# A change to a kernel

A Trainium2 kernel in raw Bass. Each change is traced through the code before it is run; then its result is given, and at the end why.

## The inputs

From the reference program:

~~~python
D_MODEL = 1024
BATCH = 1
SEQ = 256
DEPTH = 2
A_HEADS = 8
A_HEAD_DIM = 64
A_LATENT = 128
IDX_HEADS = 8
IDX_DIM = 32
TOPK_MAX = 256
Q_BLOCK = 128
R_HEADS = 4
R_DK = 128
R_DV = 128
R_CHUNK = 128
CONV_WIDTH = 31
P_HEADS = 8
P_NKEYS = 128
P_EXPERTS = P_NKEYS * P_NKEYS
P_QDIM = 256
P_TOPK = 16
P_TOKEN_BLOCK = 128
EPS = 1e-6
IN_SIZES = (A_HEADS * A_HEAD_DIM,
            A_LATENT,
            IDX_HEADS * IDX_DIM,
            IDX_DIM,
            IDX_HEADS,
            R_HEADS * R_DK,
            R_HEADS * R_DK,
            R_HEADS * R_DV,
            R_HEADS * R_DV)
W_IN_COLS = sum(IN_SIZES)
MIX_WIDTH = A_HEADS * A_HEAD_DIM + R_HEADS * R_DV
kernel_name = 'hybrid_dsa_retention_conformer_peer'
_drawn_inputs = setup_inputs
def setup_inputs(seed: int = 0) -> dict:
    key = jax.random.key(seed)
    ks = iter(jax.random.split(key, 32))
    n_even = (DEPTH + 1) // 2
    n_odd = DEPTH // 2
    D = D_MODEL
    def nrm(shape, scale):
        return jax.random.normal(next(ks), shape, jnp.float32) * scale
    def gain(shape):
        return 1.0 + nrm(shape, 0.01)
    return {
        'x': nrm((BATCH, SEQ, D), 1.0),
        'mix_norm_e': gain((n_even, D)),
        'w_in': nrm((n_even, D, W_IN_COLS), D ** -0.5),
        'kv_norm': gain((n_even, A_LATENT)),
        'w_uk': nrm((n_even, A_HEADS, A_LATENT, A_HEAD_DIM), A_HEAD_DIM ** -0.5),
        'w_uv': nrm((n_even, A_HEADS, A_LATENT, A_HEAD_DIM), A_LATENT ** -0.5),
        'w_o': nrm((n_even, MIX_WIDTH, D), MIX_WIDTH ** -0.5),
        'mix_norm_o': gain((n_odd, D)),
        'conv_w1': nrm((n_odd, D, 2 * D), D ** -0.5),
        'conv_b1': nrm((n_odd, 2 * D), 0.01),
        'conv_dw': nrm((n_odd, CONV_WIDTH, D), CONV_WIDTH ** -0.5),
        'conv_dw_b': nrm((n_odd, D), 0.01),
        'conv_ln_g': gain((n_odd, D)),
        'conv_ln_b': nrm((n_odd, D), 0.01),
        'conv_w2': nrm((n_odd, D, D), D ** -0.5),
        'conv_b2': nrm((n_odd, D), 0.01),
        'ffn_norm': gain((DEPTH, D)),
        'peer_wq': nrm((DEPTH, D, P_HEADS * P_QDIM), D ** -0.5),
        'peer_keys': nrm((DEPTH, 2, P_NKEYS, P_QDIM // 2), (P_QDIM // 2) ** -0.5),
        'peer_u': nrm((DEPTH, P_EXPERTS, D), D ** -0.5),
        'peer_v': nrm((DEPTH, P_EXPERTS, D), D ** -0.5),
        'final_norm': gain((D,)),
    }
def setup_inputs(seed=0):
    import zlib
    import numpy as np
    out = dict(_drawn_inputs(seed))
    spreads = {}
    factors = {'kv_norm': 8.0,
     'mix_norm_o': 8.0,
     'conv_b1': 8.0,
     'conv_dw_b': 5.412,
     'conv_ln_g': 8.0,
     'conv_ln_b': 8.0,
     'conv_b2': 7.175,
     'ffn_norm': 8.0,
     'peer_wq': 3.087,
     'peer_keys': 3.084,
     'peer_u': 3.387,
     'peer_v': 3.053,
     'final_norm': 5.512}
    for name, (base, spread) in spreads.items():
        noise = np.random.default_rng([zlib.crc32(name.encode()), seed]).standard_normal(out[name].shape)
        drawn = base * np.exp(spread * noise) if base else spread * noise
        out[name] = __import__('jax').numpy.asarray(drawn.astype(out[name].dtype))
    for name, factor in factors.items():
        out[name] = (out[name] * factor).astype(out[name].dtype)
    return out
~~~

## The kernel

This version passes the check below. Parts that the changes do not touch are left out, as marked.

~~~python
import concourse.bass as bass
from concourse import mybir
from contextlib import ExitStack
import numpy as np
P = 128
D = 1024
KD = D // P
TILES = 2
SEQ = TILES * P
LAYERS = 2
A_HEADS, A_DIM, LATENT = 8, 64, 128
I_HEADS, I_DIM = 8, 32
TOPK = SEQ // 4
R_HEADS, R_D = 4, 128
TAPS = 31
HIST = TAPS - 1
P_HEADS, P_TOP = 8, 16
PICKS = P_HEADS * P_TOP
# ... lines 19 to 27 left out
C_RG = C_RV + R_HEADS * R_D
C_END = C_RG + R_HEADS * R_D
W_PARTS = [(C_CKV, C_RQ), (C_QA, C_CKV), (C_RQ, C_RK), (C_RK, C_RV), (C_RV, C_RG), (C_RG, C_END)]
# ... lines 31 to 37 stand in the diff
TAKEN = -(2.0 ** 127)
OFF = -1e30
LOWEST = -3e38
# ... lines 41 to 50 left out
CP_DW, CP_BA, CP_BG, CP_DWB, CP_G, CP_B = 0, KD * TAPS, KD * TAPS + KD, KD * TAPS + 2 * KD, KD * TAPS + 3 * KD, KD * TAPS + 4 * KD
CP = CP_B + KD
def hybrid_decoder_trunk_kernel(nc, x, gains, w_in, kv_norm, uk_t, uv_w, w_o, rot, decay,
# ... lines 54 to 64 left out
    with ctx:
        def sb(name, shape, dt=f32):
            return ctx.enter_context(nc.sbuf_tensor(name, shape, dt))
        def sem(name):
            return ctx.enter_context(nc.semaphore(name))
        ring = sb("ring", [P, RING, 2 * D])
        x_tok = sb("x_tok", [P, TILES, D])
        h_tok = sb("h_tok", [P, TILES, D])
        h_t = sb("h_t", [P, KD, P])
        gain = sb("gain", [P, 2, D])
        wbuf = sb("wbuf", [P, WBUF, KD, WCOLS])
        conv_buf = sb("conv_buf", [P, KD * (HIST + P) + KD * P])
        glu = conv_buf[:, 0:KD * (HIST + P)].rearrange("p (k c) -> p k c", k=KD)
        y_t = conv_buf[:, KD * (HIST + P):].rearrange("p (k c) -> p k c", k=KD)
        z_t = h_t
        chan_sb = sb("chan_sb", [P, CP])
        gate_sig = sb("gate_sig", [P, 4, P])
        rstd_y = sb("rstd_y", [P, P])
        mean_w = sb("mean_w", [P, P])
        ident = sb("ident", [P, P])
        iota16 = sb("iota16", [P, P_TOP])
        eps = sb("eps", [P, 1])
        keys_sb = sb("keys_sb", [P, LAYERS, 2, P])
        q_t = sb("q_t", [P, 2, 2 * P])
        top_v = sb("top_v", [P, 2, 2, P_TOP])
        top_i = sb("top_i", [P, 2, 2, P_TOP], u32)
        rest = sb("rest", [P, 2, 2, P])
        best_v = sb("best_v", [P, 2, P_TOP])
        best_i = sb("best_i", [P, 2, P_TOP], u32)
        best_ab = sb("best_ab", [P, 2, 2, P_TOP], u32)
        onehot = sb("onehot", [P, 2, 2, P_TOP, P_TOP])
        e12 = sb("e12", [P, 2, 2, P_TOP])
        lead = sb("lead", [P, 2, P_TOP])
        expo = sb("expo", [P, 2, P_TOP])
        expo_sum = sb("expo_sum", [P, 2])
        gates = sb("gates", [P, TILES, PICKS])
        eidx = sb("eidx", [P, TILES, PICKS], u32)
        idx_now = sb("idx_now", [P, 2, RING], u32)
# ... lines 103 to 109 stand in the diff
        ring_flat = ring[:, :, :].rearrange("p r c -> p (r c)")
        at = [0]
        def in_ring(*dims):
# ... lines 113 to 118 left out
        w_part = [in_ring(KD, b - a) for a, b in W_PARTS]
# ... lines 120 to 127 left out
        assert at[0] <= KD * (C_RQ - C_CKV)
        decay_sb = [wbuf[:, 0, :, :].rearrange("p k c -> p (k c)")[:, 0:R_HEADS * P].rearrange("p (h c) -> p h c", h=R_HEADS)]
        at[0] = KD * (C_RQ - C_CKV)
        ql_t = [h_tok[:, 0, :], in_ring(A_HEADS * P)]
        logit.append(in_ring(A_HEADS * SEQ))
        assert at[0] <= KD * (C_RQ - C_CKV + C_CKV)
        part = KD * R_HEADS * R_D
        in_use = {(w_end - n * part) // (2 * D): job for n, job in ((4, ("rq", 1)), (2, ("rv", 1)), (1, ("rg", 1)), (0, None))}
# ... lines 136 to 151 left out
        score = in_ring(TILES, SEQ)
        decay_sb.append(ring_flat[:, dead_at:dead_at + R_HEADS * 2 * P].rearrange("p (h c) -> p h c", h=R_HEADS))
        assert at[0] <= RING * 2 * D, at[0]
# ... lines 155 to 161 stand in the diff
        ckv_raw = in_diag[:, 3 * SEQ:3 * SEQ + TILES * LATENT].rearrange("p (t c) -> p t c", t=TILES)
        mask = gate_sig[:, :, :].rearrange("p k c -> p (k c)").rearrange("p (t c) -> p t c", t=TILES)
        best8 = rstd_y[:, 0:8]
# ... lines 165 to 172 left out
        c_root = rstd_y[:, 114:116]
        c_rstd = rstd_y[:, 116:118]
        side = ctx.enter_context(nc.psum_tensor("side", [P, 4, 512], f32))
# ... lines 176 to 184 stand in the diff
        const_ready = sem("const_ready")
        gain_loaded = [sem(f"gain_loaded{i}") for i in range(2)]
        norm_root, h_ready, h_t_ps, h_t_ready = sem("norm_root"), sem("h_ready"), sem("h_t_ps"), sem("h_t_ready")
        x_ready = sem("x_ready")
        bias_added = sem("bias_added")
        proj_ps = sem("proj_ps")
        proj_read = [sem(f"proj_read{b}") for b in range(4)]
        ckv_root, c_ready = sem("ckv_root"), sem("c_ready")
        idx_ps, rel_ready, score_ready, causal_ready = sem("idx_ps"), sem("rel_ready"), sem("score_ready"), sem("causal_ready")
        taken_ready, mask_ready = sem("taken_ready"), sem("mask_ready")
        rot_ready = sem("rot_ready")
        ki_copied = sem("ki_copied")
        rg_sig = sem("rg_sig")
        ret_s_ps, ret_s_ready, ret_ps = sem("ret_s_ps"), sem("ret_s_ready"), sem("ret_ps")
        gn_var, gn_rooted, b_ready, b_t_ps, b_t_ready = sem("gn_var"), sem("gn_rooted"), sem("b_ready"), sem("b_t_ps"), sem("b_t_ready")
# ... lines 200 to 212 stand in the diff
        w2_ps = sem("w2_ps")
        stored = sem("stored")
        block = ctx.enter_context(nc.Block())
        retention_ps = [side[:, 0:2, :], pm[:, 512:1536].rearrange("p (b c) -> p b c", b=2)]
        retained_ps = [side_flat[:, 1024:1536], pm[:, 1536:2048]]
        b_t_at = [side_flat[:, 0:512], pm[:, 0:512]]
        absorbed_ps = [side[:, 0:2, :], pm[:, 1024:2048].rearrange("p (b c) -> p b c", b=2)]
        logits_at = [side_flat[:, 0:A_HEADS * P], pm[:, 0:A_HEADS * SEQ]]
# ... lines 221 to 227 stand in the diff
            return (h % 2) * 2 + h // 2
        PROJ = [("ckv", 0, 0), ("ckv", 1, 0), ("qi", 0, 0), ("ki", 0, 0), ("qi", 1, 0), ("ki", 1, 0), ("qa", 0, 1), ("c_t", 0, 0),
# ... lines 230 to 234 left out
        def _(sp):
            for t in range(TILES):
                sp.dma_start(x_tok[:, t, :], x[t * P:(t + 1) * P, :]).then_inc(x_loaded[t], 16)
                if t == 0:
                    sp.dma_start(gain[:, 0, :], gains[0:1, :].broadcast_to([P, D])).then_inc(gain_loaded[0], 16)
# ... lines 240 to 249 left out
            def load_gain(kind, e):
# ... lines 251 to 256 left out
                sp.dma_start(gain[:, g % 2, :], row.broadcast_to([P, D])).then_inc(gain_loaded[g % 2], 16)
            def multiplied(n):
                if n < 4:
                    return wo_ps, n + 1
                if n < W_PHASE[1]:
                    kinds = (["q"] * 2 + ["q", "q", "o", "o"] * 2 + ["q"] * 2)[:n - 4 + 1]
                    return (q_ps, kinds.count("q")) if kinds[-1] == "q" else (wo_ps, 4 + kinds.count("o"))
# ... lines 264 to 266 left out
                for t, first in enumerate(W_CONV):
                    if first <= n < first + KD:
                        return pw_ps, t * KD + n - first + 1
                    if first + KD <= n < first + KD + 4:
                        return w2_ps, t * 4 + n - first - KD + 1
            def load_chunks(view, first, end, start=0):
                for c in range(start, end):
# ... lines 274 to 278 left out
                    sp.dma_start(wbuf[:, n % WBUF, :, :], view[:, :, c * WCOLS:(c + 1) * WCOLS]) \
# ... lines 280 to 294 left out
            load_chunks(w1_v, W_CONV[0], KD)
            load_gain("norm", 5)
            load_chunks(w2_v, W_CONV[0] + KD, 4)
# ... lines 298 to 301 left out
            load_chunks(w1_v, W_CONV[1], KD)
            load_gain("norm", 7)
            load_chunks(w2_v, W_CONV[1] + KD, 4)
# ... lines 305 to 312 left out
        def _(pool):
            pool.memset(ident[:, :], 1.0)
            pool.memset(mean_w[:, :], 1.0 / D)
            pool.memset(eps[:, :], EPS)
            pool.iota(iota16[:, :], [[1, P_TOP]], base=0, channel_multiplier=0,
                      allow_small_or_imprecise_dtypes=True).then_inc(const_ready, 1)
# ... lines 319 to 324 stand in the diff
                last = pool.tensor_copy(ki_w[:, k, :].rearrange("p (g c) -> p g c", g=4),
                                        w_part[0][:, k, c0:c0 + I_DIM].unsqueeze(1).broadcast_to([P, 4, I_DIM]))
# ... lines 327 to 333 left out
            def gathers(p):
                layer, t = p // 2, p % 2
                rounds = PICKS // RING
                with pool.Fori(0, rounds // 2) as i:
# ... lines 338 to 351 stand in the diff
                                    pool.wait_ge(proj_ps, job_of(*in_use[r]) + 1)
                                else:
                                    pool.wait_ge(b_t_ready, 2)
                            if r >= AHEAD:
                                pool.wait_ge(gathered[r - AHEAD], i * 32 + 16 * (r0 + 1))
                            elif p or half:
                                pool.wait_ge(gathered[r - AHEAD + RING], i * 32 + 16 * r0)
                            pool.sem_inc(may_gather, 1)
                            pool.indirect_dma_start(ring[:, r, :], None, table[layer],
                                                    bass.IndirectOffsetOnAxis(idx_now[:, half, r:r + 1], 0)) \
# ... lines 362 to 366 left out
        def _(act):
            def norm(e):
# ... lines 369 to 371 left out
                else:
                    act.wait_ge(x_ready, X_OF_NORM[e])
                act.activation(h_tok[:, t, :], x_tok[:, t, :], ACT.Square, accum_out=ss[:, e:e + 1])
                act.drain()
                act.activation(root[:, e:e + 1], ss[:, e:e + 1], ACT.Sqrt, bias=eps[:, :], scale=1.0 / D).then_inc(norm_root, 1)
            def keep_h_t(e, dst):
                act.wait_ge(h_t_ps, e + 1)
                act.copy(dst, norm_at(e).rearrange("p (k c) -> p k c", k=KD)).then_inc(h_t_ready, 1)
            act.wait_ge(const_ready, 2)
# ... lines 381 to 384 left out
            def read(kind, t):
                n = job_of(kind, t)
                act.wait_ge(proj_ps, n + 1)
                return pm[:, (n % 4) * 512:(n % 4) * 512 + 512], proj_read[n % 4]
            def columns(t):
                return slice(t * P, (t + 1) * P)
# ... lines 391 to 404 left out
            def relu_index(t):
                s = P * (t + 1)
                act.wait_ge(idx_ps, t + 1)
                act.activation(rel[t].rearrange("p (a c) -> p a c", a=4), side[:, :, 0:2 * s], ACT.Relu).then_inc(rel_ready, 1)
# ... lines 409 to 414 left out
            def gate_of_retention(t):
                n = job_of("rg", t)
                act.wait_ge(proj_ps, n + 1)
                act.activation(rg[:, t, :], pm[:, (n % 4) * 512:(n % 4) * 512 + 512], ACT.Sigmoid).then_inc(rg_sig, 1)
            def root_of_group_norm(t):
                g = slice(t * R_HEADS, (t + 1) * R_HEADS)
# ... lines 421 to 470 left out
            def expert_round(p, i, between=None):
                t = p % 2
                for b in range(RING // BATCH):
                    n0 = p * PICKS + b * BATCH
                    c = slice(b * BATCH, (b + 1) * BATCH)
                    act.wait_ge(dots_ready, i * RING + (n0 + BATCH))
                    act.activation(ge[:, c], hb[:, c], ACT.Gelu)
                    act.drain()
                    for j in range(BATCH):
                        r = b * BATCH + j
                        last = act.activation(act_v[:, r:r + 1], ge[:, r:r + 1], ACT.Copy,
                                              scale=gates[:, t, ds(i * RING + r, 1)])
                    last.then_inc(act_ready, BATCH)
                    act.drain()
# ... lines 485 to 491 stand in the diff
                act.drain()
            def gate_of_glu(t, n):
# ... lines 494 to 500 stand in the diff
                act.activation(z_t[:, :, :], y_t[:, :, :], ACT.Square).then_inc(ysq_ready, 1)
            def conv_root(t):
                act.wait_ge(var_ps, t + 1)
                act.activation(rstd_y[:, :], pm[:, P:2 * P], ACT.Sqrt, bias=eps[:, :]).then_inc(root_ready, 1)
            def conv_swish(t):
                act.wait_ge(u_ready, t + 1)
                act.activation(z_t[:, :, :], y_t[:, :, :], ACT.Sigmoid).then_inc(zsig_ready, 1)
            def conv_beside(t, i, b):
                if (i, b) in CONV_GATES:
                    gate_of_glu(t, CONV_GATES.index((i, b)))
                elif (i, b) == (3, 0):
# ... lines 512 to 517 stand in the diff
            keep_query(0, 0, 0)
            keep_probs(1)
            gate_exps(0, 0, (0,))
# ... lines 521 to 560 left out
        def _(dve):
            def norm(e):
# ... lines 563 to 565 left out
                dve.drain()
                g = GAIN_LOADS.index(("norm", SAME_GAIN.get(e, e)))
                dve.wait_ge(gain_loaded[g % 2], 16 * (g // 2 + 1))
# ... lines 569 to 576 stand in the diff
            for t in range(TILES):
                dve.wait_ge(ckv_root, t + 1)
                dve.reciprocal(c_rstd[:, t:t + 1], c_root[:, t:t + 1])
                dve.drain()
                dve.scalar_tensor_tensor(out=c_tok[:, t, :], in0=ckv_raw[:, t, :], scalar=c_rstd[:, t:t + 1],
                                         in1=kvg, op0=ALU.mult, op1=ALU.mult).then_inc(c_ready, 1)
            def rotary(t, j):
# ... lines 584 to 586 left out
                ps = pm[:, (n % 4) * 512:(n % 4) * 512 + 512].rearrange("p (i a c) -> p i a c", i=2, a=2)
                tok = slice(t * P, (t + 1) * P)
                cos, sin = (rot_sb[:, w, tok].unsqueeze(1).broadcast_to([P, 2, P]) for w in range(2))
                for a in range(2):
                    dve.tensor_tensor(rot_cos[:, a, :, :], ps[:, :, a, :], cos, ALU.mult)
                    last = dve.tensor_tensor(rot_sin[:, a, :, :], ps[:, :, 1 - a, :], sin, ALU.mult)
# ... lines 593 to 595 left out
                dve.tensor_tensor(rqk[:, j, :, 1, tok], rot_cos[:, 1, :, :], rot_sin[:, 1, :, :], ALU.add).then_inc(rot_ready, 1)
                dve.drain()
            def swish_of_retention(t):
                n = job_of("rg", t)
                dve.wait_ge(rg_sig, t + 1)
                dve.tensor_tensor(rg[:, t, :], pm[:, (n % 4) * 512:(n % 4) * 512 + 512], rg[:, t, :], ALU.mult) \
                    .then_inc(proj_read[n % 4], 1)
            def index_scores(t):
# ... lines 604 to 606 left out
                dve.tensor_tensor(heads_rel, heads_rel, wi[:, t, :].unsqueeze(2).broadcast_to([P, I_HEADS, s]), ALU.mult)
                dve.drain()
                dve.tensor_reduce(score[:, t, 0:s], rel[t].rearrange("p (h s) -> p s h", h=I_HEADS), AX.X, ALU.add) \
                   .then_inc(score_ready, 1)
            def take_top(t):
# ... lines 612 to 618 left out
                dve.tensor_scalar(mask[:, t, 0:s], score[:, t, 0:s], TAKEN, OFF, ALU.not_equal, ALU.mult).then_inc(taken_ready, 1)
            def decay_scores(t):
# ... lines 621 to 623 left out
                dve.tensor_tensor(s_t[t].rearrange("p (b h) c -> p b h c", b=2),
                                  retention_ps[t][:, :, 0:2 * w].rearrange("p b (h c) -> p b h c", h=2),
                                  decay_sb[t].rearrange("p (b h) c -> p b h c", b=2), ALU.mult).then_inc(ret_s_ready, 1)
            def group_norm(t):
                ps = retained_ps[t]
                of_tile = slice(t * R_HEADS, (t + 1) * R_HEADS)
# ... lines 630 to 639 left out
                for h in range(R_HEADS):
                    g = t * R_HEADS + h
                    dve.tensor_scalar(b_tok[t][:, h * R_D:(h + 1) * R_D], ps[:, h * R_D:(h + 1) * R_D],
                                      gn_mv[:, g, 0:1], gn_rstd[:, g:g + 1], ALU.subtract, ALU.mult)
            def gate_retained(t):
                dve.drain()
                dve.tensor_tensor(b_tok[t], b_tok[t], rg[:, t, :], ALU.mult).then_inc(b_ready, 1)
            def logits(t):
# ... lines 648 to 651 left out
                dve.scalar_tensor_tensor(out=lg, in0=logits_at[t].rearrange("p (h s) -> p h s", h=A_HEADS),
                                         scalar=A_DIM ** -0.5, in1=mask[:, t, 0:s].unsqueeze(1).broadcast_to([P, A_HEADS, s]),
                                         op0=ALU.mult, op1=ALU.add)
# ... lines 655 to 658 left out
            def probs(t):
# ... lines 660 to 662 left out
                dve.tensor_reduce(row_sum, lg, AX.X, ALU.add)
                dve.drain()
                dve.reciprocal(row_inv, row_sum)
                dve.drain()
                dve.tensor_tensor(lg, lg, row_inv.unsqueeze(2).broadcast_to([P, A_HEADS, s]), ALU.mult).then_inc(prob_ready, 1)
                dve.drain()
# ... lines 669 to 675 stand in the diff
            take_top(0)
            index_scores(1)
            rotary(0, 0)
# ... lines 679 to 686 left out
            add_projected(0, 0)
            add_projected(0, 1)
            logits(1)
            for c in range(2, 4):
                add_projected(0, c)
            def heads(p, i, pair=(0, 1)):
                t = p % 2
                both = [(b, j) for b in pair for j in range(2)]
                side = {(b, j): ps_s[:, b, j * P:(j + 1) * P] for b, j in both}
                flat = {b: cand[:, b, :, :].rearrange("p a b -> p (a b)") for b in pair}
                for b in pair:
                    dve.wait_ge(s_ps, i * 2 + (p * P_HEADS + b + 1))
                    dve.sem_inc(topk_on, 1)
                    for j in range(2):
                        dve.max(top_v[:, b, j, 0:8], side[b, j])
                dve.drain()
                for b, j in both:
                    dve.max_index(top_i[:, b, j, 0:8], top_v[:, b, j, 0:8], side[b, j])
                    last = dve.match_replace(rest[:, b, j, :], top_v[:, b, j, 0:8], side[b, j], LOWEST)
# ... lines 706 to 711 left out
                for b in pair:
                    dve.tensor_tensor(cand[:, b, :, :], top_v[:, b, 0, :].unsqueeze(2).broadcast_to([P, P_TOP, P_TOP]),
                                      top_v[:, b, 1, :].unsqueeze(1).broadcast_to([P, P_TOP, P_TOP]), ALU.add)
# ... lines 715 to 734 left out
                for b in pair:
                    dve.tensor_scalar(best_ab[:, b, 0, :], best_i[:, b, :], 4, None, ALU.logical_shift_right)
                    dve.tensor_scalar(best_ab[:, b, 1, :], best_i[:, b, :], P_TOP - 1, None, ALU.bitwise_and)
                dve.drain()
                for b in pair:
                    dve.tensor_tensor(onehot[:, b, :, :, :], best_ab[:, b, :, :].unsqueeze(3).broadcast_to([P, 2, P_TOP, P_TOP]),
                                      iota16[:, :].unsqueeze(1).unsqueeze(1).broadcast_to([P, 2, P_TOP, P_TOP]), ALU.is_equal)
                dve.drain()
                for b in pair:
                    dve.tensor_tensor(onehot[:, b, :, :, :], onehot[:, b, :, :, :],
                                      top_i[:, b, :, :].unsqueeze(2).broadcast_to([P, 2, P_TOP, P_TOP]), ALU.mult)
# ... lines 746 to 749 left out
                for b in pair:
                    dve.tensor_reduce(e12[:, b, :, :], onehot[:, b, :, :, :], AX.X, ALU.add)
                    dve.tensor_scalar(gates[:, t, ds(i * (2 * P_TOP) + b * P_TOP, P_TOP)], expo[:, b, :],
                                      expo_sum[:, b:b + 1], None, ALU.mult)
                dve.drain()
                for b in pair:
                    dve.scalar_tensor_tensor(out=eidx[:, t, ds(i * (2 * P_TOP) + b * P_TOP, P_TOP)], in0=e12[:, b, 0, :],
                                             scalar=float(P), in1=e12[:, b, 1, :], op0=ALU.mult, op1=ALU.add).then_inc(picks_ready, 1)
                dve.drain()
# ... lines 759 to 786 stand in the diff
                    dve.drain()
                else:
                    dve.wait_ge(small_loaded, 32)
                    dve.memset(glu[:, :, 0:HIST], 0.0)
            def conv_pair(t, q):
# ... lines 792 to 798 stand in the diff
                    for c in tiles:
# ... lines 800 to 806 stand in the diff
                            step = dve.scalar_tensor_tensor(out=dst, in0=src, scalar=tap, in1=dst, op0=ALU.mult, op1=ALU.add)
                        step.then_inc(conv_steps, 1)
            def conv_centre(t):
                dve.wait_ge(mu_ps, t + 1)
                dve.tensor_tensor(y_t[:, :, :], y_t[:, :, :], pm[:, 0:P].unsqueeze(1).broadcast_to([P, KD, P]),
                                  ALU.subtract).then_inc(yc_ready, 1)
            def conv_norm(t):
# ... lines 814 to 816 left out
                dve.tensor_tensor(y_t[:, :, :], y_t[:, :, :], rstd_y[:, :].unsqueeze(1).broadcast_to([P, KD, P]), ALU.mult)
                dve.drain()
                for c in range(KD):
                    last = dve.tensor_scalar(y_t[:, c, :], y_t[:, c, :], chan_sb[:, CP_G + c:CP_G + c + 1],
                                             chan_sb[:, CP_B + c:CP_B + c + 1], ALU.mult, ALU.add)
                last.then_inc(u_ready, 1)
                dve.wait_ge(zsig_ready, t + 1)
                dve.tensor_tensor(z_t[:, :, :], z_t[:, :, :], y_t[:, :, :], ALU.mult).then_inc(z_ready, 1)
            def conv_out(t):
                g = GAIN_LOADS.index(("bias", t))
                dve.wait_ge(gain_loaded[g % 2], 16 * (g // 2 + 1))
# ... lines 828 to 837 stand in the diff
            probs(1)
            rotary(1, 1)
# ... lines 840 to 843 left out
            group_norm(1)
            swish_of_retention(1)
# ... lines 846 to 854 stand in the diff
            norm(3)
            with dve.Fori(0, 4) as i:
                expert_round(0, i + 3)
# ... lines 858 to 885 left out
        def _(pe):
            def norm_h_t(e):
                t = NORMS[e][1]
                pe.wait_ge(h_ready, e + 1)
                for k in range(KD):
                    last = pe.transpose(norm_at(e)[:, k * P:(k + 1) * P], h_tok[:, t, k * P:(k + 1) * P], ident[:, :])
                last.then_inc(h_t_ps, 1)
            def product(dst, lhs, rhs):
                for k in range(KD):
                    last = pe.matmul(dst, lhs(k), rhs(k), start=(k == 0), stop=(k == KD - 1))
                return last
            pe.sem_inc(v_multiplied, RING)
            pe.wait_ge(const_ready, 2)
# ... lines 899 to 901 left out
            def project(kind, t, before_last=None):
# ... lines 903 to 907 left out
                ps, w, h = pm[:, (n % 4) * 512:(n % 4) * 512 + 512], w_part[part], h_in[t]
                if kind == "ckv":
                    product(ps[:, 0:LATENT], lambda k: h[:, k, :], lambda k: w[:, k, 0:LATENT])
                    c0 = C_WI - C_CKV
                    last = product(ps[:, LATENT:LATENT + I_HEADS], lambda k: h[:, k, :], lambda k: w[:, k, c0:c0 + I_HEADS])
                elif kind == "qi":
                    c0 = C_QI - C_CKV
                    for i in range(2):
                        last = product(ps[:, i * P:(i + 1) * P], lambda k: w[:, k, c0 + i * P:c0 + (i + 1) * P], lambda k: h[:, k, :])
                elif kind == "ki":
                    pe.wait_ge(ki_copied, 1)
                    last = product(ps[:, 0:P], lambda k: ki_w[:, k, :], lambda k: h[:, k, :])
                elif kind == "qa":
                    for i in range(4):
                        last = product(ps[:, i * P:(i + 1) * P], lambda k: w[:, k, i * P:(i + 1) * P], lambda k: h[:, k, :])
                elif kind in ("rq", "rk"):
                    for i in range(2):
                        for a in range(2):
# ... lines 926 to 928 left out
                            last = product(ps[:, (2 * i + a) * P:(2 * i + a + 1) * P], lambda k: w[:, k, c0:c0 + 2 * R_D - 1:2],
                                           lambda k: h[:, k, :])
                else:
                    last = product(ps[:, :], lambda k: h[:, k, :], lambda k: w[:, k, :])
                last.then_inc(proj_ps, 1)
            def transpose_latents():
# ... lines 935 to 937 left out
                for t in range(TILES):
                    last = pe.transpose(pm[:, (n % 4) * 512 + t * P:(n % 4) * 512 + (t + 1) * P], c_tok[:, t, :], ident[:, :])
                last.then_inc(proj_ps, 1)
            def index_products(t):
# ... lines 942 to 946 left out
                for h in range(I_HEADS):
                    rows = slice((h % 4) * I_DIM, (h % 4 + 1) * I_DIM)
                    c0 = (h // 4) * s
                    last = pe.matmul(side[:, h % 4, c0:c0 + s], qi_t[rows, h // 4, t * P:(t + 1) * P], ki_t[rows, 0:s], start=True, stop=True)
                last.then_inc(idx_ps, 1)
            def retention_scores(t):
                pe.wait_ge(rot_ready, 2 * (t + 1))
                for b in range(2):
                    for h in (b, b + 2):
                        rows = slice(b * 64, b * 64 + 64)
                        for n, s in enumerate((t, 0)[:t + 1]):
                            c0 = (h // 2) * P * (t + 1) + n * P
                            for a in range(2):
                                last = pe.matmul(retention_ps[t][:, b, c0:c0 + P],
                                                 rqk[rows, 1, h // 2, a, s * P:(s + 1) * P], rqk[rows, 0, h // 2, a, t * P:(t + 1) * P],
                                                 start=(a == 0), stop=(a == 1))
                last.then_inc(ret_s_ps, 1)
            def retain(t):
# ... lines 965 to 967 left out
                for h in range(R_HEADS):
                    dst = retained_ps[t][:, h * R_D:(h + 1) * R_D]
                    v = slice(h * R_D, (h + 1) * R_D)
                    last = pe.matmul(dst, s_t[t][:, head_slot(h), 0:P], rv[:, t, v], start=True, stop=(t == 0))
                    if t:
                        last = pe.matmul(dst, s_t[t][:, head_slot(h), P:2 * P], rv[:, 0, v], start=False, stop=True)
                last.then_inc(ret_ps, 1)
            def transpose_retained(t):
                pe.wait_ge(b_ready, t + 1)
                for h in range(R_HEADS):
                    last = pe.transpose(b_t_at[t][:, h * P:(h + 1) * P], b_tok[t][:, h * R_D:(h + 1) * R_D], ident[:, :])
                last.then_inc(b_t_ps, 1)
            def absorb(t):
# ... lines 981 to 988 left out
                for h in range(A_HEADS):
                    rows = slice((h % 2) * A_DIM, (h % 2 + 1) * A_DIM)
                    last = pe.matmul(absorbed_ps[t][:, h % 2, (h // 2) * P:(h // 2 + 1) * P], ukt_sb[rows, h // 2, :],
                                     qa_t[rows, h // 2, t * P:(t + 1) * P], start=True, stop=True)
# ... lines 993 to 1005 left out
            def transpose_probs(t):
# ... lines 1007 to 1010 left out
                for k in range(t + 1):
                    for h in range(A_HEADS):
                        c0 = (k * A_HEADS + h) * P
                        last = pe.transpose(p_t_at[t][:, c0:c0 + P], logit[t][:, h * s + k * P:h * s + (k + 1) * P], ident[:, :])
                last.then_inc(p_t_ps, 1)
            def latent_sums(t):
                pe.wait_ge(p_t_ready, t + 1)
                for half in range(2):
                    for k in range(t + 1):
                        last = pe.matmul(o_at[t][:, half * 512:(half + 1) * 512], c_tok[:, k, :], p_t[t][:, k, half * 512:(half + 1) * 512],
# ... lines 1021 to 1028 left out
            def chunk(n):
                pe.wait_ge(w_loaded[n % WBUF], 16 * (n // WBUF + 1))
                return wbuf[:, n % WBUF, :, :]
# ... lines 1032 to 1037 stand in the diff
                project(kind, t)
            index_products(0)
            project("qa", 0)
# ... lines 1041 to 1070 left out
            def queries(p, i, b):
# ... lines 1072 to 1076 left out
                for j in range(2):
                    last = product(ps_q[:, b, j * P:(j + 1) * P], lambda k: wbuf[:, b, k, j * P:(j + 1) * P], lambda k: h_t[:, k, :])
# ... lines 1079 to 1087 left out
                    queries(p, i, n)
                else:
                    scores(p, i, n - 2)
# ... lines 1091 to 1111 stand in the diff
                pe.wait_ge(conv_steps, (t + 1) * KD * TAPS)
                product(pm[:, 0:P], lambda k: mean_w[:, :], lambda k: y_t[:, k, :]).then_inc(mu_ps, 1)
            def conv_variance(t):
                pe.wait_ge(ysq_ready, t + 1)
                product(pm[:, P:2 * P], lambda k: mean_w[:, :], lambda k: z_t[:, k, :]).then_inc(var_ps, 1)
# ... lines 1117 to 1123 stand in the diff
                    conv_in(t, CONV_INS.index((i, b)))
                elif (i, b) == (2, 2):
                    conv_mean(t)
# ... lines 1127 to 1185 left out
def kernel(**inputs):
# ... lines 1187 to 1191 left out
    taps = a["conv_dw"][0].T.reshape(KD, P, TAPS).transpose(1, 0, 2).reshape(P, KD * TAPS)
    arrays = {
# ... lines 1194 to 1202 left out
        "w1": a["conv_w1"][0].reshape(D, 2, KD, P).transpose(0, 2, 1, 3).reshape(D, 2 * D),
# ... lines 1204 to 1219 left out
~~~

## The check

Each version is built for the chip and then run in the instruction-level simulator with its race detector on. The run must end, and the outputs must be finite and agree with the reference within bounds. A version can fail by a data race, a semaphore race, a deadlock, NaN or inf, wrong values, a read of memory that it has not written, or a refusal by the build. The simulator fills memory that was never written with NaN and refuses most reads of bytes that still belong to an earlier tile. The race detector takes semaphore waits and drains, with what follows from them, as order. Queue order serves between TensorE's matmuls and transposes, except in the row-tile case below; on another engine it does not order a compute instruction's write after an earlier compute instruction's read, whatever the distance. It also counts as data races, when nothing orders them, two engines on one PSUM bank and 32-partition quadrant, reads included; two matmuls from different row tiles of one tiling mode into one bank and quadrant; and two Pool instructions in which different Q7 cores both read or both write the same 16 partitions, the cores being counted from each operand's start partition. A wait on an engine's compute instruction covers its earlier compute instructions. Most reads of SBUF or PSUM bytes last written under another tensor's name are refused, padding included.

## Change 1, to the kernel above

~~~diff
--- before.py
+++ after.py
@@ -31,7 +31,8 @@
 RING = 16
 AHEAD = 5
 BATCH = 4
-HALF = D // 2
+HALF = P // 2
+COLS = D // 2
 WCOLS = 256
 WBUF = 2
 MASKED = -(2.0 ** 126)
@@ -103,7 +104,10 @@
         hb = sb("hb", [P, RING])
         ge = sb("ge", [P, RING])
         act_v = sb("act_v", [P, RING])
-        diag = sb("diag", [P, 2 * BATCH, P])
+        diag_all = sb("diag_all", [P, 8 * P])
+        diag = diag_all[:, 0:2 * BATCH * HALF].rearrange("p (k c) -> p k c", k=2 * BATCH)
+        cand = diag_all[:, 4 * P:8 * P].rearrange("p (h a b) -> p h a b", h=2, a=P_TOP)
+        ident2 = sb("ident2", [P, HALF])
         ss = sb("ss", [P, len(NORMS)])
         root = sb("root", [P, len(NORMS)])
         rstd = sb("rstd", [P, len(NORMS)])
@@ -155,7 +159,7 @@
         h_in = [conv_buf[:, t * D:(t + 1) * D].rearrange("p (k c) -> p k c", k=KD) for t in range(TILES)]
         mix_t = [h_in[0], h_in[0]]
         ki_w = h_t
-        in_diag = diag[:, :, :].rearrange("p k c -> p (k c)")
+        in_diag = diag_all[:, :]
         rot_cos = onehot[:, 0, :, :, :].rearrange("p a b c -> p (a b c)").rearrange("p (a i c) -> p a i c", a=2, i=2)
         rot_sin = in_diag[:, 0:2 * SEQ].rearrange("p (a i c) -> p a i c", a=2, i=2)
         kvg = in_diag[:, 2 * SEQ:2 * SEQ + LATENT]
@@ -176,9 +180,8 @@
         side_flat = side[:, :, :].rearrange("p b c -> p (b c)")
         ps_s = side[:, 0:2, :]
         ps_q = side[:, 0:2, 2 * P:4 * P]
-        acc = side[:, 2, :]
-        cand = side[:, 3, :].rearrange("p (h a b) -> p h a b", h=2, a=P_TOP)
         pm = ctx.enter_context(nc.psum_tensor("pm", [P, 4 * 512], f32))
+        acc = [[side[:, 2, :], side[:, 3, :]], [pm[:, 1024:1536], pm[:, 1536:2048]]]
         x_loaded = [sem(f"x_loaded{t}") for t in range(TILES)]
         w_in_loaded = [sem(f"w_in_loaded{i}") for i in range(len(W_PARTS))]
         rot_loaded, uk_loaded, small_loaded, decay_loaded = sem("rot_loaded"), sem("uk_loaded"), sem("small_loaded"), sem("decay_loaded")
@@ -200,13 +203,13 @@
         ql_ps, ql_ready = sem("ql_ps"), sem("ql_ready")
         logit_ps, logit_ready, expo_ready, prob_ready = sem("logit_ps"), sem("logit_ready"), sem("attn_exp"), sem("prob_ready")
         p_t_ps, p_t_ready, o_ps, o_ready, a_ps, a_ready = (sem(n) for n in ("p_t_ps", "p_t_ready", "o_ps", "o_ready", "a_ps", "a_ready"))
-        wo_ps = sem("wo_ps")
+        wo_ps, projected_added = sem("wo_ps"), sem("projected_added")
         w_loaded = [sem(f"w_loaded{i}") for i in range(WBUF)]
         q_ps, q_t_ready, s_ps, s_read, topk_on = sem("q_ps"), sem("q_t_ready"), sem("s_ps"), sem("s_read"), sem("topk_on")
         lead_ready, gate_exp, picks_ready = sem("lead_ready"), sem("gate_exp"), sem("picks_ready")
         gathered = [sem(f"gathered{r}") for r in range(RING)]
         idx_copied, may_gather = sem("idx_copied"), sem("may_gather")
-        dots_ready, act_ready, diag_ready, v_added, v_multiplied = (sem(n) for n in ("dots_ready", "act_ready", "diag_ready", "v_added", "v_multiplied"))
+        dots_ready, act_ready, diag_ready, pair_on, v_multiplied = (sem(n) for n in ("dots_ready", "act_ready", "diag_ready", "pair_on", "v_multiplied"))
         pw_ps, sig_ready, glu_ready = sem("pw_ps"), sem("sig_ready"), sem("glu_ready")
         conv_steps, mu_ps, yc_ready, ysq_ready, var_ps, root_ready, u_ready, zsig_ready, z_ready = (
             sem(n) for n in ("conv_steps", "mu_ps", "yc_ready", "ysq_ready", "var_ps", "root_ready", "u_ready", "zsig_ready", "z_ready"))
@@ -221,7 +224,7 @@
         p_t_at = [side_flat[:, 1024:2048], pm[:, :]]
         o_at = [side_flat[:, 0:1024], pm[:, 512:1536]]
         a_at = [side_flat[:, 1536:2048], pm[:, 1536:2048]]
-        wo_at = [[side_flat[:, c * 512:c * 512 + WCOLS] for c in range(4)], [pm[:, c * 512:c * 512 + WCOLS] for c in range(4)]]
+        wo_at = [[side_flat[:, c * 512:c * 512 + WCOLS] for c in range(4)], [pm[:, c % 2 * 512:c % 2 * 512 + WCOLS] for c in range(4)]]
         def norm_at(e):
             return side_flat[:, 1024:2048] if e == 2 else pm[:, 1024:2048] if e == 1 else pm[:, 0:1024]
         def head_slot(h):
@@ -319,6 +322,8 @@
             pool.wait_ge(const_ready, 1)
             pool.affine_select(out=ident[:, :], in_=ident[:, :], compare_op=ALU.is_equal, fill=0.0, base=0,
                                pattern=[[-1, P]], channel_multiplier=1).then_inc(const_ready, 1)
+            pool.wait_ge(const_ready, 2)
+            pool.tensor_tensor(ident2[:, :], ident[:, 0:HALF], ident[:, HALF:P], ALU.add).then_inc(const_ready, 1)
             c0 = C_KI - C_CKV
             pool.wait_ge(w_in_loaded[0], 16)
             for k in range(KD):
@@ -338,14 +343,13 @@
                     for half in range(2):
                         r0 = p * rounds + half
                         pool.wait_ge(picks_ready, i * 2 + (r0 + 1))
-                        pool.wait_ge(v_added, i * (2 * RING) + (r0 * RING + 1))
+                        pool.wait_ge(v_multiplied, i * (2 * RING) + (r0 * RING + 1))
                         pool.sem_inc(may_gather, 1)
                         pool.tensor_copy(idx_now[:, half, :], eidx[:, t, ds(i * (2 * RING) + half * RING, RING)]) \
                             .then_inc(idx_copied, 1)
                         pool.wait_ge(idx_copied, i * 2 + (r0 + 1))
                         for r in range(RING):
                             freed = r0 * RING + r + 1
-                            pool.wait_ge(v_added, i * (2 * RING) + freed)
                             pool.wait_ge(v_multiplied, i * (2 * RING) + freed)
                             if p == 0 and half == 0 and r in in_use:
                                 if in_use[r]:
@@ -485,7 +489,7 @@
                     act.wait_ge(v_multiplied, i * RING + (RING + n0 - BATCH))
                     for j in range(BATCH):
                         r = b * BATCH + j
-                        act.activation(diag[:, (b % 2) * BATCH + j, :], ident[:, :], ACT.Copy,
+                        act.activation(diag[:, (b % 2) * BATCH + j, :], ident2[:, :], ACT.Copy,
                                        scale=act_v[:, r:r + 1]).then_inc(diag_ready, 1)
                     if between:
                         between(b)
@@ -494,7 +498,7 @@
                 c = n % 4
                 act.wait_ge(pw_ps, t * KD + n + 1)
                 act.wait_ge(glu_ready, t * KD + n + 1)
-                act.activation(gate_sig[:, c, :], pm[:, c * 512 + P:c * 512 + 2 * P], ACT.Sigmoid,
+                act.activation(gate_sig[:, c, :], pm[:, c % 2 * 512 + P:c % 2 * 512 + 2 * P], ACT.Sigmoid,
                                bias=chan_sb[:, CP_BG + n:CP_BG + n + 1]).then_inc(sig_ready, 1)
             def conv_square(t):
                 act.wait_ge(yc_ready, t + 1)
@@ -512,6 +516,7 @@
                     conv_root(t)
                 elif (i, b) == (3, 1):
                     conv_swish(t)
+            act.wait_ge(const_ready, 3)
             norm(2)
             exp_logits(1)
             keep_input(2)
@@ -569,8 +574,7 @@
                 dve.scalar_tensor_tensor(out=h_tok[:, t, :], in0=x_tok[:, t, :], scalar=rstd[:, e:e + 1],
                                          in1=gain[:, g % 2, :], op0=ALU.mult, op1=ALU.mult).then_inc(h_ready, 1)
             dve.sem_inc(s_read, 2)
-            dve.sem_inc(glu_ready, 4)
-            dve.sem_inc(v_added, RING)
+            dve.sem_inc(glu_ready, 2)
             norm(0)
             norm(1)
             dve.wait_ge(uk_loaded, 48)
@@ -669,7 +673,7 @@
             def add_projected(t, c):
                 dve.wait_ge(wo_ps, 4 * t + c + 1)
                 xs = x_tok[:, t, c * WCOLS:(c + 1) * WCOLS]
-                dve.tensor_tensor(xs, xs, wo_at[t][c], ALU.add)
+                dve.tensor_tensor(xs, xs, wo_at[t][c], ALU.add).then_inc(projected_added, 1)
                 if c == 3:
                     dve.drain().then_inc(x_ready, 1)
             index_scores(0)
@@ -759,28 +763,26 @@
             def expert_round(p, i, between=None):
                 t = p % 2
                 rounds = PICKS // RING
-                xs = x_tok[:, t, 0:HALF]
-                def dot(r):
+                for r in range(RING):
+                    if between:
+                        between(r)
                     dve.wait_ge(gathered[r], i * 16 + 16 * (p * rounds + 1))
                     dve.scalar_tensor_tensor(out=ring[:, r, 0:D], in0=ring[:, r, 0:D], scalar=1.0, in1=h_tok[:, t, :],
                                              op0=ALU.mult, op1=ALU.mult, accum_out=hb[:, r:r + 1]).then_inc(dots_ready, 1)
-                def add_v(r):
-                    n = p * PICKS + r
-                    if r % BATCH == 0:
-                        dve.wait_ge(act_ready, i * RING + (n + BATCH))
-                    dve.wait_ge(v_added, i * RING + (n + RING))
-                    dve.scalar_tensor_tensor(out=xs, in0=ring[:, r, D:D + HALF], scalar=act_v[:, r:r + 1], in1=xs,
-                                             op0=ALU.mult, op1=ALU.add).then_inc(v_added, 1)
-                for r in range(RING + BATCH):
-                    if between:
-                        between(r)
-                    if r < RING:
-                        dot(r)
-                    if r >= BATCH:
-                        add_v(r - BATCH)
             def close_sum(p):
+                t = p % 2
                 dve.wait_ge(v_multiplied, RING + (p + 1) * PICKS)
-                dve.tensor_copy(x_tok[:, p % 2, HALF:D], acc).then_inc(x_ready, 1)
+                for i in range(2):
+                    rows = slice(i * HALF, (i + 1) * HALF)
+                    for c in range(2):
+                        dve.tensor_copy(x_tok[rows, t, c * COLS:(c + 1) * COLS], acc[i][c][rows, :])
+                dve.drain()
+                for i in range(2):
+                    rows, others = slice(i * HALF, (i + 1) * HALF), slice((1 - i) * HALF, (2 - i) * HALF)
+                    for c in range(2):
+                        xs = x_tok[rows, t, c * COLS:(c + 1) * COLS]
+                        last = dve.tensor_tensor(xs, xs, acc[i][c][others, :], ALU.add)
+                last.then_inc(x_ready, 1)
             def glu_history(t):
                 if t:
                     dve.tensor_copy(glu[:, :, 0:HIST], glu[:, :, P:P + HIST])
@@ -792,7 +794,7 @@
                 tiles = range(2 * q, 2 * q + 2)
                 for c in tiles:
                     dve.wait_ge(sig_ready, t * KD + c + 1)
-                    dve.scalar_tensor_tensor(out=glu[:, c, HIST:HIST + P], in0=pm[:, (c % 4) * 512:(c % 4) * 512 + P],
+                    dve.scalar_tensor_tensor(out=glu[:, c, HIST:HIST + P], in0=pm[:, c % 2 * 512:c % 2 * 512 + P],
                                              scalar=chan_sb[:, CP_BA + c:CP_BA + c + 1], in1=gate_sig[:, c % 4, :],
                                              op0=ALU.add, op1=ALU.mult).then_inc(glu_ready, 1)
                 for w in range(TAPS):
@@ -800,7 +802,7 @@
                         src, dst = glu[:, c, w:w + P], y_t[:, c, :]
                         tap = chan_sb[:, CP_DW + c * TAPS + w:CP_DW + c * TAPS + w + 1]
                         if w == 0:
-                            dve.wait_ge(glu_ready, 4 + t * KD + c + 1)
+                            dve.wait_ge(glu_ready, 2 + t * KD + c + 1)
                             step = dve.tensor_scalar(dst, src, tap, chan_sb[:, CP_DWB + c:CP_DWB + c + 1], ALU.mult, ALU.add)
                         else:
                             dve.wait_ge(conv_steps, (4 * t + q) * 2 * TAPS + 2 * (w - 1) + c % 2 + 1)
@@ -828,10 +830,9 @@
                 dve.tensor_tensor(x_tok[:, t, :], x_tok[:, t, :], gain[:, g % 2, :], ALU.add).then_inc(bias_added, 1)
                 dve.drain()
                 for c in range(4):
-                    n = 4 * t + c
-                    dve.wait_ge(w2_ps, n + 1)
+                    dve.wait_ge(w2_ps, 4 * t + c // 2 * 2 + 2)
                     xs = x_tok[:, t, c * WCOLS:(c + 1) * WCOLS]
-                    dve.tensor_tensor(xs, xs, pm[:, c * 512:c * 512 + WCOLS], ALU.add)
+                    dve.tensor_tensor(xs, xs, pm[:, c * WCOLS:(c + 1) * WCOLS], ALU.add)
                 dve.drain().then_inc(x_ready, 1)
             dve.wait_ge(const_ready, 2)
             norm(2)
@@ -846,9 +847,11 @@
             gate_retained(1)
             expert_round(0, 0)
             heads(0, 1)
+            for c in range(2):
+                add_projected(1, c)
             expert_round(0, 1)
             heads(0, 2)
-            for c in range(4):
+            for c in range(2, 4):
                 add_projected(1, c)
             expert_round(0, 2)
             heads(0, 3)
@@ -1032,6 +1035,8 @@
             def output_product(t, c):
                 pe.wait_ge(a_ready, t + 1)
                 pe.wait_ge(b_t_ready, t + 1)
+                if t and c >= 2:
+                    pe.wait_ge(projected_added, 4 + c - 1)
                 w = chunk(W_O[t] + c + (t and c // 2 * 2))
                 product(wo_at[t][c], lambda k: mix_t[t][:, k, :], lambda k: w[:, k, :]).then_inc(wo_ps, 1)
             for kind, t in (("ckv", 0), ("ckv", 1), ("qi", 0), ("ki", 0), ("qi", 1), ("ki", 1)):
@@ -1091,21 +1096,35 @@
             def open_sum(p):
                 if p:
                     pe.wait_ge(x_ready, (0, 3, 5, 7)[p])
-                pe.matmul(acc, ident[:, :], x_tok[:, p % 2, HALF:D], start=True, stop=False)
+                for c in range(2):
+                    for j in range(2):
+                        for i in range(2):
+                            rows = slice(i * HALF, (i + 1) * HALF)
+                            out_rows = slice(j * HALF, (j + 1) * HALF)
+                            pe.matmul(acc[i][c][out_rows, :], ident[rows, out_rows], x_tok[rows, p % 2, c * COLS:(c + 1) * COLS],
+                                      start=True, stop=False)
             def expert_round(p, i, between=None, last=False):
-                for r in range(RING):
-                    n = p * PICKS + r
-                    pe.wait_ge(diag_ready, i * RING + (n + 1))
-                    pe.matmul(acc, diag[:, r % (2 * BATCH), :], ring[:, r, D + HALF:2 * D],
-                              start=False, stop=(last and r == RING - 1)) \
-                        .then_inc(v_multiplied, 1)
-                    if between and (r + 1) % BATCH == 0:
-                        between(r // BATCH)
+                for r0 in range(0, RING, 2):
+                    n = p * PICKS + r0
+                    pe.wait_ge(diag_ready, i * RING + (n + 2))
+                    pe.sem_inc(pair_on, 1)
+                    for c in range(2):
+                        for r in (r0, r0 + 1):
+                            for half in range(2):
+                                rows = slice(half * HALF, (half + 1) * HALF)
+                                j = (half + r) % 2
+                                step = pe.matmul(acc[half][c][j * HALF:(j + 1) * HALF, :], diag[rows, r % (2 * BATCH), :],
+                                                 ring[rows, r, D + c * COLS:D + (c + 1) * COLS],
+                                                 start=False, stop=(last and r >= RING - 2))
+                            if c:
+                                step.then_inc(v_multiplied, 1)
+                    if between and (r0 + 2) % BATCH == 0:
+                        between(r0 // BATCH)
             def conv_in(t, c):
                 w = chunk(W_CONV[t] + c)
                 pe.wait_ge(glu_ready, t * KD + c + 1)
                 for j in range(2):
-                    last = product(pm[:, (c % 4) * 512 + j * P:(c % 4) * 512 + (j + 1) * P],
+                    last = product(pm[:, c % 2 * 512 + j * P:c % 2 * 512 + (j + 1) * P],
                                    lambda k: w[:, k, j * P:(j + 1) * P], lambda k: h_t[:, k, :])
                 last.then_inc(pw_ps, 1)
             def conv_mean(t):
@@ -1117,7 +1136,7 @@
             def conv_out(t, c):
                 pe.wait_ge(z_ready, t + 1)
                 w = chunk(W_CONV[t] + KD + c)
-                dst = pm[:, c * 512:c * 512 + WCOLS]
+                dst = pm[:, c * WCOLS:(c + 1) * WCOLS]
                 product(dst, lambda k: z_t[:, k, :], lambda k: w[:, k, :]).then_inc(w2_ps, 1)
             def conv_beside(t, i, b):
                 if (i, b) in CONV_INS:
~~~

### Trace

1. Diff inventory.
- `HALF` becomes 64 and `COLS` becomes 512.
- `diag_all` is [P,1024]. `diag` takes columns 0:512 as 8x64, and `cand` leaves PSUM for columns 512:1024. `ident2` [P,64] is new.
- `acc[0]` is side banks 2 and 3; `acc[1]` is pm banks 2 and 3.
- `projected_added` and `pair_on` are added, and `v_added` is dropped.
- `wo_at[1]`, the conv inputs and gates, and `conv_out` move into pm banks 0 and 1. The `glu_ready` credit drops from 4 to 2.
- Pool builds `ident2` as `const_ready` 3.
- DVE `expert_round` keeps only the dots. `close_sum`, `open_sum` and PE `expert_round` work in 64-row halves.
- The `add_projected(1, c)` calls are split 2+2.

2. Space. The `sb` list gives, in bytes: ring 131072; x_tok, h_tok and gain 24576; h_t 4096; wbuf 16384; conv_buf 9152; chan_sb 1152; gate_sig 2048; rstd_y, mean_w and ident 1536; iota16 and eps 68; keys and q_t 4096; top_v and top_i 512; rest 2048; best_v, best_i and best_ab 512; onehot 4096; e12, lead, expo and expo_sum 520; gates and eidx 2048; idx_now 128; hb, ge and act_v 192; diag_all 4096; ident2 256. The sum is 208588, plus three small statistics tensors. The limit is about 208 KiB. The growth is 256 bytes, so it fits. PSUM is still side and pm, eight banks.

3. `ident2`. `ident[:, 0:HALF] + ident[:, HALF:P]` gives 1 at (p, p mod 64). Pool waits `const_ready` 2 first, and each core reads only its own partitions. ACT waits `const_ready` 3 before the work that reaches `expert_round`. The write is covered.

4. `diag_all`. Is anything live under `cand`? `rot_sin` uses 0:512, `kvg` 512:640 and `ckv_raw` 768:1024. DVE reads the last two in the latent norm, long before `heads`, with drains between. All are one tensor name, so no foreign bytes are read. 2·16·16 = 512 columns match. `cand` and `diag` are disjoint, so ACT writing `diag` beside `heads` does not touch `cand`. Other views in lines 165 to 172 are left out.

5. Arithmetic of `open_sum`. For i=j, `ident[rows, out_rows]` is a 64x64 identity and x goes in. For i≠j it is zero and 0 goes in. Each matmul is `start=True` on all 512 columns of 64 partitions. By the Trainium skill's PSUM page, `first_mm` clears only the quadrants written, so j=1 does not undo j=0.

6. Arithmetic of a round. For r=0, half 0 writes `acc[0][c][0:64]` and half 1 writes `acc[1][c][64:128]`. For r=1 they write [64:128] and [0:64]. For r=15 the pattern is that of r=1. Each gives act[half·64+m]·v[half·64+m] at output row m of block j. `close_sum` copies the block on the token's own rows, drains, then adds the other block. The x term lies in the i=j block and is counted once. All experts and columns 0:1024 are covered.

7. Operands of the closing add. `in0` and the output are SBUF rows i·64; `in1` is PSUM rows (1-i)·64. Only one SBUF tensor input exists, so the Vector page's quadrant hang (two SBUF inputs) does not apply. Only one input is PSUM, as the PSUM page requires.

8. Row tiles. Do two row tiles meet in one bank? Half 0 touches only side 2 and 3; half 1 only pm 2 and 3. `acc[half][c]` keeps them apart, and each accumulation stays in one row tile, so queue order serves.

9. `v_multiplied`. It begins at 16. For the pair 0,1 the increments come in the c=1 pass on the half-1 matmuls, after both c=0 passes, and a wait on them covers the earlier matmuls. ACT batch 2 (n0=8) waits 16+8-4=20, so r 0..3 are done before their slots are overwritten. Batch 0 of the next round waits 28, freeing r 8..11. PE waits `diag_ready` n+2, inside one ACT batch, so pairing closes no cycle.

10. Removed `v_added`. The ring's value half was read by DVE; only PE reads it now. Pool waits `v_multiplied` for the slot, and that follows diag, activation and dot, so the dot's in-place write is ordered too. `act_v` is now read by ACT alone, with `act.drain()` before reuse. `act_ready` and `pair_on` have no printed waiter, which is harmless.

11. `close_sum` order. It waits 16+(p+1)·128, after every PE read of x_tok and every accumulation. The single `x_ready` increment sits on the last add, so the thresholds 3, 5 and 7 keep their meaning and the next `open_sum` cannot overwrite unread banks.

12. `wo_at[1]`. c=2 reuses bank 0 and waits `projected_added` 5: four from tile 0 plus `add_projected(1,0)`. c=3 waits 6. Can c=2 wait on a later DVE action? DVE makes those adds after `heads(0,1)`, before `expert_round(0,1)`. The printed `kinds` put queries 0 to 3 before o0 and o1, then two more queries before o2. That agrees if the PE calls follow the chunks; their places are left out.

13. Conv credits. `conv_in(2)` waits 3 = 2 plus the glu of c=0, freeing bank 0. `conv_in(7)` waits 8, which includes c=5, freeing bank 1. `conv_in(1,0)` waits 9, which includes c=6. The tap wait 2+t·8+c+1 matches. `gate_sig` still has four slots and its wait is stricter. Could PE wait too early? DVE `conv_pair(t,0)` needs only gates 0 and 1, and DVE can run about a ring ahead of PE. Positions in `CONV_INS` are left out.

14. `conv_out`. c=0 and c=1 share bank 0. The second start clears bits, not the finished data. DVE waits 4t+2, then 4t+4, so it never reads a bank PE is still writing. Mean, variance and root use bank 0 and finish before `z_ready`.

15. pm banks 2 and 3 at `open_sum(0)`. Tile 1 attention used them: `retained_ps[1]`, `absorbed_ps[1]`, `a_at[1]`. DVE finishes `group_norm(1)` and `gate_retained(1)` before its first dot. `output_product(1, c)` waits `a_ready` 2 and `b_t_ready` 2. If `open_sum(0)` follows it on PE, these close the reuse; its call is left out. Similarly, `between(r)` formerly ran for r 16 to 19, and whether any caller used those is left out.

16. Weighing. No printed line shows a fault. The riskiest new access is the half-1 accumulator in pm banks 2 and 3. Within the rounds, the moves to banks 0 and 1 and the `x_ready` waits close it. The residue is hidden placement: a race at `open_sum(0)`, or a hang from the smaller conv credit or the lost `between` calls. A pass is forecast.

Verdict before the run: it passes the check (chance of passing: 73 in 100).

### Result

The version passed the check. It also gave the right result on a Trainium2 chip.

## Why change 1 passed

A near version failed with a data race:

~~~text
PsumBankConflict: PSUM bank conflict (core 0): DVE READ(pm) and the earlier PE WRITE(pm) both use PSUM bank 5, partitions 0-31, and nothing orders them: the earlier instruction is PE instruction #776 and engine DVE is only synchronized with PE instructions through #768.
Prior Instruction I-6643 :  PE Matmult out=[dt.float32@pm_set+768:[[2048, 128], [1, 256]]] in=[dt.float32@wbuf_set+3840:[[4096, 128], [1, 256]], dt.float32@conv_buf_set+896:[[2288, 128], [1, 128]]] start_tensor_calc=False stop_tensor_calc=True tile_size=(128, 128) tile_position=(0, 0)  update:S[wo_ps]++1
[cut]
~~~

From that version to this one (the hunks that bear on the fault; 8 others are left out):

~~~diff
--- before.py
+++ after.py
@@ -204,5 +204,5 @@
         logit_ps, logit_ready, expo_ready, prob_ready = sem("logit_ps"), sem("logit_ready"), sem("attn_exp"), sem("prob_ready")
         p_t_ps, p_t_ready, o_ps, o_ready, a_ps, a_ready = (sem(n) for n in ("p_t_ps", "p_t_ready", "o_ps", "o_ready", "a_ps", "a_ready"))
-        wo_ps = sem("wo_ps")
+        wo_ps, projected_added = sem("wo_ps"), sem("projected_added")
         w_loaded = [sem(f"w_loaded{i}") for i in range(WBUF)]
         q_ps, q_t_ready, s_ps, s_read, topk_on = sem("q_ps"), sem("q_t_ready"), sem("s_ps"), sem("s_read"), sem("topk_on")
@@ -225,5 +225,5 @@
         o_at = [side_flat[:, 0:1024], pm[:, 512:1536]]
         a_at = [side_flat[:, 1536:2048], pm[:, 1536:2048]]
-        wo_at = [[side_flat[:, c * 512:c * 512 + WCOLS] for c in range(4)], [pm[:, c * WCOLS:(c + 1) * WCOLS] for c in range(4)]]
+        wo_at = [[side_flat[:, c * 512:c * 512 + WCOLS] for c in range(4)], [pm[:, c % 2 * 512:c % 2 * 512 + WCOLS] for c in range(4)]]
         def norm_at(e):
             return side_flat[:, 1024:2048] if e == 2 else pm[:, 1024:2048] if e == 1 else pm[:, 0:1024]
@@ -674,5 +674,5 @@
                 dve.wait_ge(wo_ps, 4 * t + c + 1)
                 xs = x_tok[:, t, c * WCOLS:(c + 1) * WCOLS]
-                dve.tensor_tensor(xs, xs, wo_at[t][c], ALU.add)
+                dve.tensor_tensor(xs, xs, wo_at[t][c], ALU.add).then_inc(projected_added, 1)
                 if c == 3:
                     dve.drain().then_inc(x_ready, 1)
@@ -849,7 +848,9 @@
             expert_round(0, 0)
             heads(0, 1)
+            for c in range(2):
+                add_projected(1, c)
             expert_round(0, 1)
             heads(0, 2)
-            for c in range(4):
+            for c in range(2, 4):
                 add_projected(1, c)
             expert_round(0, 2)
@@ -1035,4 +1036,6 @@
                 pe.wait_ge(a_ready, t + 1)
                 pe.wait_ge(b_t_ready, t + 1)
+                if t and c >= 2:
+                    pe.wait_ge(projected_added, 4 + c - 1)
                 w = chunk(W_O[t] + c + (t and c // 2 * 2))
                 product(wo_at[t][c], lambda k: mix_t[t][:, k, :], lambda k: w[:, k, :]).then_inc(wo_ps, 1)
~~~

The easiest break is tile 1's output projection. DVE adds chunk c to `x_tok` while PE already computes chunk c+1, so consecutive chunks need different PSUM banks.

Here `wo_at` puts tile 1 at `pm[:, c % 2 * 512:c % 2 * 512 + WCOLS]`: chunks 0 and 2 in global bank 4, chunks 1 and 3 in bank 5 (`side` fills banks 0 to 3). Reuse is held by `pe.wait_ge(projected_added, 4 + c - 1)`. Chunk 2 waits for 5, the read of chunk 0; chunk 3 waits for 6, the read of chunk 1. The adds of chunks 0 and 1 now stand before `expert_round(0, 1)`.

The near version used `pm[:, c * WCOLS:(c + 1) * WCOLS]`, so chunks 2 and 3 shared bank 5. The message's write starts at `pm_set+768`, 3·256, which is chunk 3's last matmul, #776. DVE was synchronized through #768, eight matmuls earlier. The unnamed DVE read is likely `add_projected(1, 2)`, whose wait is `wo_ps` 7.

The deciding rule, in the message and on the Trainium skill's PSUM page, is that two engines may not use one bank and quadrant unordered, even in disjoint columns. The near version on a chip: not run.

The trace in hindsight. The forecast was right. Step 12 decided most of it: it counted the waits 5 and 6 and the place of the adds, but did not say that DVE's read of one chunk and PE's write of the next lie in different banks, which is what the near version got wrong. Steps 12, 13 and 15 rested on left-out call positions (the PE calls, `CONV_INS`, `open_sum(0)`, callers of `between`), and step 4 on left-out views. The pass settles for the simulator that those placements neither deadlock nor race.

To carry over. When PSUM outputs are packed into fewer banks, check each engine's read of one chunk against PE's write of the next by bank and quadrant, not by column, and give each reused bank a wait on the read that frees it.
